# A change to a kernel

A Trainium2 kernel in raw Bass. Each change is traced through the code before it is run; then its result is given, and at the end why.

## The inputs

From the reference program:

~~~python
D_MODEL = 2048
BATCH = 1
SEQ = 256
DEPTH = 2
HEAD_DIM = 64
ATTN_WIDTH = D_MODEL // 2
N_Q_HEADS = ATTN_WIDTH // HEAD_DIM
N_KV_HEADS = N_Q_HEADS // 4
Q_PER_KV = N_Q_HEADS // N_KV_HEADS
KV_WIDTH = N_KV_HEADS * HEAD_DIM
WINDOW = 128
ATTN_BLOCK = 128
SSM_WIDTH = D_MODEL - ATTN_WIDTH
SSM_HEAD_DIM = 64
SSM_HEADS = SSM_WIDTH // SSM_HEAD_DIM
SSM_GROUPS = 4
HEADS_PER_GROUP = SSM_HEADS // SSM_GROUPS
D_STATE = 128
CONV_WIDTH = 4
CHUNK = 128
CONV_CH = SSM_WIDTH + 2 * SSM_GROUPS * D_STATE
MIX_WIDTH = ATTN_WIDTH + SSM_WIDTH
SPLIT_SIZES = (ATTN_WIDTH, KV_WIDTH, KV_WIDTH, SSM_WIDTH, CONV_CH, SSM_HEADS)
IN_PROJ_WIDTH = sum(SPLIT_SIZES)
SPLIT_POINTS = tuple(int(s) for s in np.cumsum(SPLIT_SIZES)[:-1])
D_FF = ((8 * D_MODEL // 3 + 255) // 256) * 256
EPS = 1e-6
DT_MIN = 0.001
DT_MAX = 0.1
kernel_name = 'hybrid_swa_sink_mamba2_parallel_heads'
_drawn_inputs = setup_inputs
def setup_inputs(seed: int = 0) -> dict:
    key = jax.random.key(seed)
    ks = jax.random.split(key, 20)
    f32 = jnp.float32
    def nrm(k, shape, scale):
        return jax.random.normal(k, shape, f32) * scale
    log_dt = jax.random.uniform(ks[9], (DEPTH, SSM_HEADS), f32,
                                float(np.log(DT_MIN)), float(np.log(DT_MAX)))
    dt0 = jnp.exp(log_dt)
    dt_bias = dt0 + jnp.log(-jnp.expm1(-dt0))
    return {
        'x': nrm(ks[0], (BATCH, SEQ, D_MODEL), 1.0),
        'attn_norm_w': 1.0 + nrm(ks[1], (DEPTH, D_MODEL), 0.02),
        'w_in': nrm(ks[2], (DEPTH, D_MODEL, IN_PROJ_WIDTH), D_MODEL ** -0.5),
        'q_norm_w': 1.0 + nrm(ks[3], (DEPTH, HEAD_DIM), 0.02),
        'k_norm_w': 1.0 + nrm(ks[4], (DEPTH, HEAD_DIM), 0.02),
        'sinks': nrm(ks[5], (DEPTH, N_Q_HEADS), 0.5),
        'conv_w': nrm(ks[6], (DEPTH, CONV_WIDTH, CONV_CH), CONV_WIDTH ** -0.5),
        'conv_b': nrm(ks[7], (DEPTH, CONV_CH), 0.02),
        'dt_bias': dt_bias,
        'a_log': jnp.log(jax.random.uniform(ks[8], (DEPTH, SSM_HEADS), f32, 1.0, 16.0)),
        'd_skip': 1.0 + nrm(ks[10], (DEPTH, SSM_HEADS), 0.1),
        'ssm_norm_w': 1.0 + nrm(ks[11], (DEPTH, SSM_WIDTH), 0.02),
        'w_out': nrm(ks[12], (DEPTH, MIX_WIDTH, D_MODEL), MIX_WIDTH ** -0.5),
        'ffn_norm_w': 1.0 + nrm(ks[13], (DEPTH, D_MODEL), 0.02),
        'w_gate': nrm(ks[14], (DEPTH, D_MODEL, D_FF), D_MODEL ** -0.5),
        'w_up': nrm(ks[15], (DEPTH, D_MODEL, D_FF), D_MODEL ** -0.5),
        'w_down': nrm(ks[16], (DEPTH, D_FF, D_MODEL), D_FF ** -0.5),
    }
def setup_inputs(seed=0):
    import zlib
    import numpy as np
    out = dict(_drawn_inputs(seed))
    spreads = {}
    factors = {'q_norm_w': 8.0,
     'k_norm_w': 8.0,
     'sinks': 87.978,
     'ssm_norm_w': 3.326,
     'ffn_norm_w': 3.181}
    for name, (base, spread) in spreads.items():
        noise = np.random.default_rng([zlib.crc32(name.encode()), seed]).standard_normal(out[name].shape)
        drawn = base * np.exp(spread * noise) if base else spread * noise
        out[name] = __import__('jax').numpy.asarray(drawn.astype(out[name].dtype))
    for name, factor in factors.items():
        out[name] = (out[name] * factor).astype(out[name].dtype)
    return out
~~~

## The kernel

This version passes the check below. Parts that the changes do not touch are left out, as marked.

~~~python
import math
from contextlib import ExitStack
import concourse.bass as bass
from concourse import mybir
ALU = mybir.AluOpType
ACT = mybir.ActivationFunctionType
F32 = mybir.dt.float32
F32R = mybir.dt.float32r
BF16 = mybir.dt.bfloat16
AX_X = mybir.AxisListType.X
P = 128
N = 512
HEAD = 64
Q_PER_KV = 4
CONV_W = 4
EPS = 1e-6
NEG = -1.0e30
RING = 4
WARM = 12
LEAD = 3
B_, C_ = 2, 3
def hybrid_decoder(nc, x, attn_norm_w, w_in, q_norm_w, k_norm_w, sinks, conv_w, conv_b, dt_bias, a_log,
                   d_skip, ssm_norm_w, w_out, ffn_norm_w, w_gate, w_up, w_down, out):
    DEPTH, D, _ = w_in.shape
    T = x.shape[1] // P
    TOK = T * P
    KT = D // P
    HQ = sinks.shape[1]
    HKV = HQ // Q_PER_KV
    HS = dt_bias.shape[1]
    GROUPS = 4
    HPG = HS // GROUPS
    GW = HPG * HEAD
    FF = w_gate.shape[2]
    FCH = FF // N
    DCH = D // N
    CT = N // P
    PPG = KT // 2
    assert T == 2 and KT == 16 and HQ == 16 and HS == 16 and FF == FCH * N and PPG % RING == 0
    KV_COL = HQ * HEAD
    Z_COL = KV_COL + 2 * HKV * HEAD
    XBC_COL = Z_COL + HS * HEAD
    DT_COL = XBC_COL + conv_b.shape[1]
    IN_COLS = [XBC_COL + N * j for j in range(4)] + [KV_COL, 0, N, Z_COL, Z_COL + N]
    G_IN = len(IN_COLS)
    OUT_ROWS = [0, 2, 4, 8, 10, 6, 12, 14]
    P_OUT = G_IN * PPG
    P_FF = P_OUT + DCH * PPG
    FT = FF // P
    PER_FF = 2 * PPG
    P_DOWN = P_FF + FCH * PER_FF
    DOWN = FT // 2
    PAIRS = P_DOWN + DCH * DOWN
    ALL = DEPTH * PAIRS
    GROUPS_ALL = G_IN + DCH + 2 * FCH + DCH
    def bank_of(layer, idx):
        return 2 * ((layer * GROUPS_ALL + idx) % 2)
    def in_bank(layer, g):
        return bank_of(layer, g)
    def out_bank(layer, n):
        return bank_of(layer, G_IN + n)
    def gate_bank(layer, c):
        return bank_of(layer, G_IN + DCH + 2 * c)
    def up_bank(layer, c):
        return bank_of(layer, G_IN + DCH + 2 * c + 1)
    def down_bank(layer, n):
        return bank_of(layer, G_IN + DCH + 2 * FCH + n)
    V_ATTN, V_FFN, V_SSM, V_CB, V_CW = 0, KT, 2 * KT, 2 * KT + 8, 2 * KT + 8 + 16
    V_Q = V_CW + CONV_W * 16
    V_K = V_Q + 1
    VROWS = V_K + 1
    SLOPES = [float(2.0 ** (-8.0 * (h + 1) / HQ)) for h in range(HQ)]
    ctx = ExitStack()
    with ctx:
        def sb(name, shape, dt=F32, align=32):
            return ctx.enter_context(nc.sbuf_tensor(name, shape, dt, align_bytes=align))
        def sem(name):
            return ctx.enter_context(nc.semaphore(name))
        ps = ctx.enter_context(nc.psum_tensor("ps", [P, 8, N], F32))
        raw = sb("raw", [P, RING, 2, N], F32, 512)
        w_hi = sb("w_hi", [P, RING, 2, N], F32R, 512)
        w_lo = sb("w_lo", [P, RING, 2, N], F32R, 512)
        xr = sb("xr", [P, T, D], F32, 512)
        ea = sb("ea", [P, HS])
        h_hi = sb("h_hi", [P, KT, TOK], F32R, 64)
        h_lo = sb("h_lo", [P, KT, TOK], F32R, 64)
        stage = sb("stage", [P, 2, T, N])
        ident = sb("ident", [P, P])
        identb = sb("identb", [P, P], BF16)
        tri = sb("tri", [P, P])
        ones = sb("ones", [P, P])
        maskb = sb("maskb", [P, HPG, P], BF16)
        dist = sb("dist", [P, 3 * P])
        MEANS = [D, HEAD, GW]
        numbers = sb("numbers", [P, 8])
        vrows = sb("vrows", [VROWS, P])
        vecs = sb("vecs", [P, VROWS])
        qw = sb("qw", [P, 1])
        dtb = sb("dtb", [P, HS])
        alog = sb("alog", [P, HS])
        dskip = sb("dskip", [P, HS])
        sink = sb("sink", [P, HQ])
        wdt = sb("wdt", [P, KT, HS])
        wdt_s = sb("wdt_s", [P, KT * 2 * HS + P - 2 * HS], F32R)
        wdt_parts = wdt_s[:, 0:KT * 2 * HS].rearrange("p (k a h) -> p k a h", a=2, h=HS)
        ssx = sb("ssx", [P, T, DCH])
        xsum = sb("xsum", [P, T])
        rsv = sb("rsv", [P, T])
        rs = sb("rs", [P, T])
        ssq = sb("ssq", [P, T, 8])
        rqv = sb("rqv", [P, T, 8])
        rq = sb("rq", [P, T, 8])
        ssg = sb("ssg", [P, 2, T, 2])
        rgv = sb("rgv", [P, T, 2])
        rg = sb("rg", [P, T, 2])
        rsb = sb("rsb", [P, TOK])
        dta_ = sb("dta", [P, T, HS])
        dt = sb("dt", [P, T, HS])
        cums = sb("cums", [P, 3, HS])
        ncum = sb("ncum", [P, T, HS])
        crest = sb("crest", [P, T, HS])
        PIECE = 32
        cpart = sb("cpart", [P, T, 4, PIECE], BF16)
        cumT = sb("cumT", [P, TOK], BF16)
        pick = sb("pick", [P, HS], BF16)
        togo = sb("togo", [P, HS])
        ecum = sb("ecum", [P, HS])
        dte = sb("dte", [P, HS])
        vaug = sb("vaug", [P, T, HKV, HEAD + 1])
        mx = sb("mx", [P, 4, 2, T])
        es = sb("es", [P, 2, 2, T])
        den = sb("den", [P, 2, 2, T])
        TILE = TOK * 4
        at_hi = (229344 - 2 * FT * TILE) // 1024 * 1024
        at_lo = at_hi + FT * TILE
        m_hi = f_hi = nc.alloc_sbuf_tensor_at("f_hi", [P, FT, TOK], F32R, offset=at_hi)
        m_lo = f_lo = nc.alloc_sbuf_tensor_at("f_lo", [P, FT, TOK], F32R, offset=at_lo)
        sp = nc.alloc_sbuf_tensor_at("sp", [P, 6, T, HS], F32, offset=at_lo + FT * TILE)
        dtx = nc.alloc_sbuf_tensor_at("dtx", [P, T, HS], F32, offset=at_lo + FT * TILE + 6 * T * HS * 4)
        free = {at_hi + KT * TILE: at_lo, at_lo + KT * TILE: at_lo + FT * TILE}
        def under(name, shape):
            size = 4 * math.prod(shape[1:])
            for at, end in free.items():
                if at + size <= end:
                    del free[at]
                    free[at + size] = end
                    return nc.alloc_sbuf_tensor_at(name, shape, F32, offset=at)
            raise ValueError(name)
        acc = under("acc", [P, CT, TOK])
        bt = under("bt", [P, GROUPS, TOK])
        ctm = under("ctm", [P, GROUPS, TOK])
        ys = under("ys", [P, T, HS * HEAD])
        kT = under("kT", [P, HKV, TOK])
        qT = under("qT", [P, HQ // 2, TOK])
        sc = under("sc", [P, 2, 2, 3 * P])
        decay = under("decay", [P, 2, HPG, P])
        pT = under("pT", [P, 2, 3 * P])
        btok = under("btok", [P, GROUPS, P])
        xdt = under("xdt", [P, 2, GW])
        dx = under("dx", [P, 2, GW])
        ao = under("ao", [P, 2, T, P])
        xde = under("xde", [P, GW])
        state = under("state", [P, GW])
        dtT = under("dtT", [P, TOK])
        raw_landed = [sem(f"raw_landed{i}") for i in range(RING)]
        hi_split = sem("hi_split")
        lo_split = sem("lo_split")
        pair_used = sem("pair_used")
        act_evac = sem("act_evac")
        mixed_added, down_added = sem("mixed_added"), sem("down_added")
        x_landed = [sem(f"x_landed{n}") for n in range(4)]
        rows_landed = sem("rows_landed")
        params_landed = sem("params_landed")
        set_up, ident_ready, const_ready = sem("set_up"), sem("ident_ready"), sem("const_ready")
        vec_psum, vec_ready = sem("vec_psum"), sem("vec_ready")
        xT_psum, h_hi_ready, h_lo_ready = sem("xT_psum"), sem("h_hi_ready"), sem("h_lo_ready")
        x_squares, x_sums, rs_ready = sem("x_squares"), sem("x_sums"), sem("rs_ready")
        wdt_hi_ready, wdt_lo_ready, dt_psum = sem("wdt_hi_ready"), sem("wdt_lo_ready"), sem("dt_psum")
        dtT_ready, dt_turned = sem("dtT_ready"), sem("dt_turned")
        cpart_ready, cumT_psum, cumT_ready = sem("cpart_ready"), sem("cumT_psum"), sem("cumT_ready")
# ... lines 181 to 199 left out
            def __init__(self, eng, s):
                self.eng, self.s, self.n = eng, s, 0
            def done(self, ins):
                self.n += 1
                ins.then_inc(self.s, 1)
                self.eng.wait_ge(self.s, self.n)
        def load_x(eng, n):
            cols = slice(n * N, (n + 1) * N)
            eng.dma_start(xr[:, :, cols], x[0, :, cols].rearrange("(t p) d -> p t d", p=P)).then_inc(x_landed[n], 16)
        block = ctx.enter_context(nc.Block())
        @block.sync
        def _(sp):
            load_x(sp, 0)
            def load_pair(slot, pair, source):
                sp.wait_ge(lo_split, pair + 1)
                sp.dma_start(raw[:, slot, :, :], source.rearrange("o (k p) n -> p (o k) n", p=P)) \
                    .then_inc(raw_landed[slot], 16)
            def load_rows(layer):
                one = slice(layer, layer + 1)
# ... lines 219 to 225 left out
                for at, src in ((V_Q, q_norm_w), (V_K, k_norm_w)):
                    sp.dma_start(vrows[at:at + 1, :].rearrange("o (w d) -> o w d", w=2),
                                 src[one, :].unsqueeze(1).broadcast_to([1, 2, HEAD])).then_inc(rows_landed, 16)
            def store(n):
                sp.wait_ge(down_added, (DEPTH - 1) * DCH + n + 1)
                sp.dma_start(out[0, :, n * N:(n + 1) * N].rearrange("(t p) d -> p t d", p=P),
                             xr[:, :, n * N:(n + 1) * N]).then_inc(stored, 16)
            def source(layer, p):
                one = slice(layer, layer + 1)
                if p < P_OUT:
                    w, r, col = w_in, 2 * (p % PPG), IN_COLS[p // PPG]
                elif p < P_FF:
                    w, r, col = w_out, OUT_ROWS[p % PPG], (p - P_OUT) // PPG * N
                elif p < P_DOWN:
                    c, q = (p - P_FF) // PER_FF, (p - P_FF) % PER_FF
                    w, r, col = (w_gate, w_up)[q // PPG], 2 * (q % PPG), c * N
                else:
                    n, q = (p - P_DOWN) // DOWN, (p - P_DOWN) % DOWN
                    w, r, col = w_down, 2 * q, n * N
                return w[one, r * P:(r + 2) * P, col:col + N]
            for layer in range(DEPTH):
                for p in range(PAIRS):
                    load_pair(p % RING, layer * PAIRS + p, source(layer, p))
                    if layer == 0 and p == 1:
                        load_rows(0)
                    if layer + 1 < DEPTH and p == P_DOWN - PER_FF:
                        load_rows(layer + 1)
                    if layer == DEPTH - 1 and p >= P_DOWN + DOWN and (p - P_DOWN) % DOWN == 8:
                        store((p - P_DOWN) // DOWN - 1)
            store(DCH - 1)
            sp.wait_ge(stored, DCH * 16)
        @block.gpsimd
        def _(pool):
            own = Steps(pool, pool_step)
            def once(ins, n=[0]):
                n[0] += 1
                ins.then_inc(set_up, 1)
                pool.wait_ge(set_up, n[0])
            for s, credit in ((lo_split, RING), (pair_used, RING)):
                pool.memset(numbers[:, 5:6], 0.0).then_inc(s, credit)
                once(pool.memset(numbers[:, 6:7], 0.0))
            once(pool.memset(ident[:, :], 0.0))
            once(pool.affine_select(out=ident[:, :], in_=ident[:, :], compare_op=ALU.not_equal, fill=1.0, base=0,
                                    pattern=[[-1, P]], channel_multiplier=1))
            pool.memset(numbers[:, 7:8], 0.0).then_inc(ident_ready, 1)
            once(pool.memset(ones[:, :], 1.0))
            once(pool.affine_select(out=tri[:, :], in_=ones[:, :], compare_op=ALU.is_ge, fill=0.0, base=0,
                                    pattern=[[1, P]], channel_multiplier=-1))
            once(pool.tensor_copy(identb[:, :], ident[:, :]))
            load_x(pool, 1)
            once(pool.memset(maskb[:, :, :], 0.0))
            once(pool.affine_select(out=maskb[:, :, :], in_=maskb[:, :, :], compare_op=ALU.is_ge, fill=NEG, base=0,
                                    pattern=[[0, HPG], [1, P]], channel_multiplier=-1))
            once(pool.iota(dist[:, 0:P], pattern=[[1, P]], base=0, channel_multiplier=-1,
                           allow_small_or_imprecise_dtypes=True))
            once(pool.iota(dist[:, P:3 * P], pattern=[[1, 2 * P]], base=-P, channel_multiplier=-1,
                           allow_small_or_imprecise_dtypes=True))
            once(pool.affine_select(out=dist[:, 0:P], in_=dist[:, 0:P], compare_op=ALU.is_ge, fill=NEG, base=0,
                                    pattern=[[-1, P]], channel_multiplier=1))
            once(pool.affine_select(out=dist[:, P:3 * P], in_=dist[:, P:3 * P], compare_op=ALU.is_ge, fill=NEG,
                                    base=P, pattern=[[-1, 2 * P]], channel_multiplier=1))
            once(pool.affine_select(out=dist[:, P:3 * P], in_=dist[:, P:3 * P], compare_op=ALU.is_gt, fill=NEG,
                                    base=0, pattern=[[1, 2 * P]], channel_multiplier=-1))
            for i, value in enumerate([1.0 / n for n in MEANS] + [EPS, -0.5]):
                once(pool.memset(numbers[:, i:i + 1], value))
            once(pool.memset(vaug[:, :, :, HEAD:HEAD + 1], 1.0))
            load_x(pool, 2)
            once(pool.memset(cpart[:, :, :, :], 0.0))
            once(pool.tensor_tensor(crest[:, 0, :], ident[:, 0:HS], ident[:, PIECE:PIECE + HS], ALU.add))
            once(pool.tensor_tensor(pick[:, :], crest[:, 0, :], ident[:, 2 * PIECE:2 * PIECE + HS], ALU.add))
            once(pool.memset(wdt_s[:, KT * 2 * HS:].bitcast(F32), 0.0))
            load_x(pool, 3)
            pool.memset(numbers[:, 7:8], 0.0).then_inc(const_ready, 1)
            for layer in range(DEPTH):
# ... lines 300 to 304 left out
                def power(out_, v, total, n, done):
                    def const(i):
                        c = numbers[:, i:i + 1]
                        return c.broadcast_to([P, v.shape[1]]) if len(v.shape) == 2 else \
                            c.unsqueeze(2).broadcast_to([P, v.shape[1], v.shape[2]])
                    own.done(pool.tensor_tensor(v, total, const(MEANS.index(n)), ALU.mult))
                    own.done(pool.tensor_tensor(v, v, const(3), ALU.add))
                    done(pool.tensor_tensor(out_, v, const(4), ALU.pow))
# ... lines 313 to 330 left out
                def scan_inputs(u):
# ... lines 332 to 334 left out
                    def spread(v):
                        return v.unsqueeze(2).broadcast_to([P, HPG, HEAD])
                    def heads(v):
                        return v.rearrange("p (h d) -> p h d", d=HEAD)
# ... lines 339 to 345 left out
                    x_in = heads(ys[:, c, cols])
                    pool.tensor_tensor(heads(xdt[:, b, :]), x_in, spread(dt[:, c, hs]), ALU.mult).then_inc(xdt_ready, 1)
                    if c == 0:
                        pool.tensor_tensor(heads(xde[:, :]), x_in, spread(dte[:, hs]), ALU.mult).then_inc(xdt_ready, 1)
# ... lines 350 to 376 left out
        def _(pe):
            def products(slot, pair, rows, bank, lhs_hi, lhs_lo, first, last):
                pe.wait_ge(lo_split, pair + (1 + RING))
                for k in range(2):
                    for lhs, w in ((lhs_hi, w_hi), (lhs_lo, w_hi), (lhs_hi, w_lo)):
                        for t in range(T):
                            done = nc.tensor.matmul(ps[:, bank + t, :], lhs[:, rows + k, t * P:(t + 1) * P],
                                                    w[:, slot, k, :],
                                                    start=(first and k == 0 and w is w_hi and lhs is lhs_hi),
                                                    stop=(last and k == 1 and w is w_lo))
                done.then_inc(pair_used, 1)
            def turned(bank, tiles, s, parts=1):
                for i, (at, src) in enumerate(tiles):
                    done = nc.tensor.transpose(ps[0:src.shape[1], bank + at // N, at % N:at % N + src.shape[0]],
                                               src, ident[0:src.shape[0], 0:src.shape[0]])
                    if (i + 1) % (len(tiles) // parts) == 0:
                        done.then_inc(s, 1)
            def chunk_tiles(v, n=CT):
                return [(m * TOK + t * P, v(t)[:, m * P:(m + 1) * P]) for m in range(n) for t in range(T)]
            def turn_x(layer, norm, n):
                if norm == 1:
                    pe.wait_ge(mixed_added, layer * DCH + (n + 1))
                elif layer == 0:
                    pe.wait_ge(x_landed[n], 16)
                else:
                    pe.wait_ge(down_added, (layer - 1) * DCH + (n + 1))
                if n >= 2:
                    pe.wait_ge(h_lo_ready, layer * 16 + (norm * 8 + 2 * (n - 1)))
                turned(4 + 2 * (n % 2), chunk_tiles(lambda t: xr[:, t, n * N:(n + 1) * N]), xT_psum, 2)
            def conv_in(layer, j):
                pe.wait_ge(act_evac, layer * G_IN + (j + 1))
                if j:
                    pe.wait_ge(tok_ready, layer * 3 + j)
                else:
                    pe.wait_ge(h_lo_ready, layer * 16 + 8)
                turned(4, chunk_tiles(lambda t: stage[:, j % 2, t, :]), ch_psum)
            def conv_out(layer, j):
                pe.wait_ge(silu_ready, layer * 4 + (j + 1))
                if j == B_:
                    tiles = [(g * P, bt[:, g, 0:P]) for g in range(GROUPS)]
                else:
                    tiles = [(t * N + m * P, acc[:, m, t * P:(t + 1) * P]) for t in range(T) for m in range(CT)]
                turned(4, tiles, tok_psum)
            def dt_products(layer):
                pe.wait_ge(wdt_lo_ready, layer + 1)
                for k in range(KT):
                    for h in (h_hi, h_lo):
                        done = nc.tensor.matmul(ps[:, 6, 0:TOK], wdt_s[:, k * 2 * HS:k * 2 * HS + P], h[:, k, :],
                                                start=(k == 0 and h is h_hi), stop=(k == KT - 1 and h is h_lo))
                done.then_inc(dt_psum, 1)
            def turn_dt(layer):
                pe.wait_ge(dtT_ready, layer + 1)
                turned(7, [(t * P, dtT[:, t * P:(t + 1) * P]) for t in range(T)], dt_turned)
            def cumulate(layer):
                pe.wait_ge(const_ready, 1)
                pe.wait_ge(dta_ready, layer * 2 + 2)
                for t in range(T):
                    nc.tensor.matmul(ps[:, 6, t * HS:(t + 1) * HS], tri[:, :], dta_[:, t, :], start=True, stop=True)
                nc.tensor.matmul(ps[:, 6, 2 * HS:3 * HS], ones[:, :], dta_[:, 0, :], start=True, stop=True) \
                    .then_inc(cum_psum, 1)
            def turn_cum(layer):
                pe.wait_ge(cpart_ready, layer + 1)
                for t in range(T):
                    last = nc.tensor.matmul(ps[:, 7, t * P:(t + 1) * P],
                                            cpart[:, t, :, :].rearrange("p a h -> p (a h)"), identb[:, :],
                                            start=True, stop=True)
                last.then_inc(cumT_psum, 1)
            def scan_a(layer, u):
                g, c = u // 2, u % 2
                if u == 0:
                    pe.wait_ge(silu_ready, layer * 4 + 4)
                    pe.wait_ge(cum_ready, layer + 1)
                    pe.wait_ge(cumT_ready, layer + 1)
                else:
                    pe.wait_ge(y_ready, layer * 8 + u)
                    pe.wait_ge(state_ready, layer * 4 + (u + 1) // 2)
                nc.tensor.matmul(ps[:, 6, :], identb[:, :], maskb[:, :, :].rearrange("p h l -> p (h l)"),
                                 start=True, stop=False, skip_group_check=True)
                for k in range(HPG):
                    h = g * HPG + k
                    nc.tensor.matmul(ps[:, 6, k * P:(k + 1) * P], pick[:, h:h + 1].broadcast_to([P, P]),
                                     cumT[:, c * P:(c + 1) * P], start=False, stop=(k == HPG - 1), skip_group_check=True)
                cols = slice(c * P, (c + 1) * P)
                nc.tensor.matmul(ps[:, 7, 0:P], bt[:, g, cols], ctm[:, g, cols], start=True, stop=True) \
                    .then_inc(seg_psum, 1)
            def scan_b(layer, u):
# ... lines 463 to 465 left out
                for k in range(HPG):
                    nc.tensor.matmul(ps[:, 7, 2 * P + k * HEAD:2 * P + (k + 1) * HEAD], decay[:, u % 2, k, :],
                                     xdt[:, u % 2, k * HEAD:(k + 1) * HEAD], start=True, stop=True)
                if c == 0:
                    if g == 0:
                        pe.wait_ge(tok_ready, layer * 3 + 3)
                    last = nc.tensor.matmul(ps[:, 6, 0:GW], btok[:, g, :], xde[:, :], start=True, stop=True)
                else:
                    pe.wait_ge(state_ready, layer * 4 + (g + 1))
# ... lines 475 to 504 left out
            def turn_p(layer, a):
                pe.wait_ge(p_ready, layer * 8 + (a + 1))
                if a == 1:
                    pe.wait_ge(qkT_ready, layer * 3 + 3)
                if a:
                    pe.wait_ge(pT_act, layer * 8 + a)
                    pe.wait_ge(pT_dve, layer * 8 + a)
                turned(4, [(half * N + i * P, sc[:, a % 2, half, i * P:(i + 1) * P])
                           for half in range(2) for i in range(3)], pT_psum)
            def weigh_v(layer, a):
# ... lines 515 to 522 left out
                for half in range(2):
                    o = [ps[:, 6, (half * T + t) * w:(half * T + t + 1) * w] for t in range(T)]
                    nc.tensor.matmul(o[0], pT[:, half, 0:P], vaug[:, 0, j, :], start=True, stop=True)
                    nc.tensor.matmul(o[1], pT[:, half, P:2 * P], vaug[:, 0, j, :], start=True, stop=False)
                    last = nc.tensor.matmul(o[1], pT[:, half, 2 * P:3 * P], vaug[:, 1, j, :], start=False, stop=True)
                last.then_inc(pv_psum, 1)
            def turn_ao(layer, a):
                pe.wait_ge(ao_ready, layer * 8 + (a + 1))
                if a >= 6:
                    pe.wait_ge(ma_lo, layer * 8 + a)
                turned(7, [(t * P, ao[:, a % 2, t, :]) for t in range(T)], aoT_psum)
            def turn_g(layer, z):
                pe.wait_ge(g_normed, layer * 4 + 2 * (z + 1))
                if z:
                    pe.wait_ge(mg_lo, layer * 4 + 2)
                turned(4, chunk_tiles(lambda t: ys[:, t, z * N:(z + 1) * N]), gT_psum, 2)
            def products_turned(slot, pair, rows, bank, first, last):
                pe.wait_ge(lo_split, pair + (1 + RING))
                for k in range(2):
                    for m in range(CT):
                        for h, w in ((h_hi, w_hi), (h_lo, w_hi), (h_hi, w_lo)):
                            done = nc.tensor.matmul(ps[:, bank + m // 2, m % 2 * TOK:(m % 2 + 1) * TOK],
                                                    w[:, slot, k, m * P:(m + 1) * P], h[:, rows + k, :],
                                                    start=(first and k == 0 and w is w_hi and h is h_hi and m % 2 == 0),
                                                    stop=(last and k == 1 and w is w_lo), skip_group_check=True)
                done.then_inc(pair_used, 1)
            def spread_rs(layer):
                pe.wait_ge(rs_ready, layer * 2 + 2)
                for t in range(T):
                    last = nc.tensor.transpose(ps[:, 6, t * P:(t + 1) * P], rs[:, t:t + 1].broadcast_to([P, P]),
                                               ident[:, :])
                last.then_inc(rsb_psum, 1)
            def turn_vecs(layer):
                pe.wait_ge(rows_landed, layer * 112 + 112)
                turned(6, [(0, vrows[:, :])], vec_psum)
            pe.wait_ge(ident_ready, 1)
            for _ in range(WARM):
                nc.tensor.matmul(ps[:, 5, 0:P], ident[:, :], ident[:, :], start=True, stop=True)
            for layer in range(DEPTH):
                base = layer * PAIRS
                if layer == 0:
                    turn_vecs(layer)
# ... lines 565 to 567 left out
                for g in range(G_IN):
# ... lines 569 to 574 left out
                    for q in range(PPG):
                        p = g * PPG + q
                        if g == 0:
                            pe.wait_ge(h_lo_ready, layer * 16 + (q + 1))
                        products(q % RING, base + p, 2 * q, in_bank(layer, g), h_hi, h_lo, q == 0, q == PPG - 1)
                        if layer == 0 and p in (0, 2):
                            turn_x(layer, 0, 2 + p // 2)
# ... lines 582 to 634 left out
                for c in range(FCH):
# ... lines 636 to 639 left out
                    for q in range(PPG):
                        if c == 0:
                            pe.wait_ge(h_lo_ready, layer * 16 + (8 + q + 1))
                        products_turned(q % RING, base + (P_FF + c * PER_FF + q), 2 * q, gate_bank(layer, c),
                                        q == 0, q == PPG - 1)
                        if c == 0 and q == 1:
# ... lines 646 to 650 left out
                    for q in range(PPG):
                        products_turned(q % RING, base + (P_FF + c * PER_FF + PPG + q), 2 * q, up_bank(layer, c),
                                        q == 0, q == PPG - 1)
                        if c == 0 and q == 0:
                            spread_rs(layer)
                for n in range(DCH):
# ... lines 657 to 662 left out
                    for q in range(DOWN):
                        if n == 0 and q % 2 == 0:
                            pe.wait_ge(ff_lo, layer * FCH + (q // 2 + 1))
                        products(q % RING if n % 2 == 0 else (q + 2) % RING, base + (P_DOWN + n * DOWN + q), 2 * q,
                                 down_bank(layer, n), f_hi, f_lo, q == 0, q == DOWN - 1)
                        if layer + 1 < DEPTH and n == 0 and q == 0:
                            turn_vecs(layer + 1)
                        if layer + 1 < DEPTH and n and q == 1:
                            if n == 2:
                                pe.wait_ge(vec_ready, layer + 2)
                            turn_x(layer + 1, 0, n - 1)
        @block.scalar
        def _(act):
            own = Steps(act, act_step)
            def split(pair):
                slot = pair % RING
                act.wait_ge(raw_landed[slot], 16 * (pair // RING + 1))
                act.wait_ge(pair_used, pair + 1)
                nc.scalar.copy(w_hi[:, slot, :, :], raw[:, slot, :, :]).then_inc(hi_split, 1)
            def turned_hi(dst, row, bank, vec, turned_, first, s):
                for b in range(2):
                    act.wait_ge(turned_, first + b)
                    for k in range(2):
                        m = 2 * b + k
                        last = nc.scalar.activation(dst[:, row + m, :], ps[:, bank + b, k * TOK:(k + 1) * TOK],
                                                    ACT.Copy, scale=vecs[:, vec + m:vec + m + 1])
                    last.then_inc(s, 1)
            def x_hi(layer, norm, n):
                turned_hi(h_hi, CT * n, 4 + 2 * (n % 2), (V_ATTN, V_FFN)[norm] + CT * n, xT_psum,
                          layer * 16 + (norm * 8 + 2 * n + 1), h_hi_ready)
            def squares(layer, out_, src, total, last=False):
                ins = nc.scalar.activation(out_, src, ACT.Square, accum_out=total)
                if last:
                    ins.then_inc(x_squares, 1)
                else:
                    own.done(ins)
            def x_square(layer, i):
                t, half = i // 2, i % 2
                for n in (2 * half, 2 * half + 1):
                    act.wait_ge(x_landed[n], 16)
                squares(layer, stage[:, 0].rearrange("p t n -> p (t n)"), xr[:, t, half * 2 * N:(half + 1) * 2 * N],
                        ssx[:, t, half:half + 1], i == 3)
            def x_chunk_squares(layer, norm, n):
                if norm:
                    act.wait_ge(mixed_added, layer * DCH + (n + 1))
                else:
                    act.wait_ge(down_added, (layer - 1) * DCH + (n + 1))
                for t in range(T):
                    squares(layer, stage[:, 0, t, :], xr[:, t, n * N:(n + 1) * N], ssx[:, t, n:n + 1],
                            n == DCH - 1 and t == T - 1)
            def evacuate(layer, g):
                act.wait_ge(pair_used, layer * PAIRS + ((g + 1) * PPG + RING))
                if g == 0:
                    act.wait_ge(rs_ready, layer * 2 + 1)
# ... lines 717 to 735 left out
            def silu(layer, j):
                act.wait_ge(conv_ready, layer * 4 + (j + 1))
                dst = bt if j == B_ else ctm if j == C_ else acc
                nc.scalar.activation(dst[:, :, :], acc[:, :, :], ACT.Silu).then_inc(silu_ready, 1)
            def to_tokens(layer, j):
                act.wait_ge(tok_psum, layer * 3 + (j + 1))
                if j == B_:
                    last = nc.scalar.copy(btok[:, :, :], ps[:, 4, :].rearrange("p (g s) -> p g s", g=GROUPS))
                else:
                    for t in range(T):
                        last = nc.scalar.copy(ys[:, t, j * N:(j + 1) * N], ps[:, 4 + t, :])
                last.then_inc(tok_ready, 1)
            def scale_qk(layer, k):
                act.wait_ge(qkT_psum, layer * 3 + (k + 1))
                for b in range(2):
                    dst = kT[:, 2 * b:2 * b + 2, :] if k == 0 else qT[:, 4 * (k - 1) + 2 * b:4 * (k - 1) + 2 * b + 2, :]
                    last = nc.scalar.activation(dst, ps[:, 4 + b, :].rearrange("p (a c) -> p a c", a=2), ACT.Copy,
                                                scale=vecs[:, V_K:V_K + 1] if k == 0 else qw[:, :])
                last.then_inc(qkT_ready, 1)
            def decays(layer, u):
                g, c = u // 2, u % 2
                act.wait_ge(seg_psum, layer * 8 + (u + 1))
                for k in range(HPG):
                    h = g * HPG + k
                    last = nc.scalar.activation(decay[:, u % 2, k, :], ps[:, 6, k * P:(k + 1) * P], ACT.Exp,
                                                bias=ncum[:, c, h:h + 1])
                last.then_inc(decay_ready, 1)
            def exps(layer, a):
                act.wait_ge(sc_ready, layer * 8 + (a + 1))
                for half in range(2):
                    for t in range(T):
                        v = sc[:, a % 2, half, t * P:(2 * t + 1) * P]
                        nc.scalar.activation(v, v, ACT.Exp, bias=mx[:, 2, half, t:t + 1])
                nc.scalar.activation(es[:, a % 2, :, :], mx[:, 3, :, :], ACT.Exp).then_inc(p_ready, 1)
            def p_out(layer, a):
                act.wait_ge(pT_psum, layer * 8 + (a + 1))
                nc.scalar.copy(pT[:, 0, :], ps[:, 4, 0:3 * P]).then_inc(pT_act, 1)
            def ao_hi(layer, a):
                act.wait_ge(aoT_psum, layer * 8 + (a + 1))
                nc.scalar.copy(m_hi[:, a, :], ps[:, 7, 0:TOK]).then_inc(ma_hi, 1)
            def gate_squares(layer, z):
                act.wait_ge(gated, layer * 2 + (z + 1))
                for t in range(T):
                    for g in range(2):
                        ins = nc.scalar.activation(stage[:, 1 - z, t, g * GW:(g + 1) * GW],
                                                   ys[:, t, z * N + g * GW:z * N + (g + 1) * GW], ACT.Square,
                                                   accum_out=ssg[:, z, t, g:g + 1])
                ins.then_inc(g_squares, 1)
            def g_hi(layer, z):
                turned_hi(m_hi, 8 + CT * z, 4, V_SSM + CT * z, gT_psum, layer * 4 + (2 * z + 1), mg_hi)
            def rsb_out(layer):
                act.wait_ge(rsb_psum, layer + 1)
                nc.scalar.copy(rsb[:, :], ps[:, 6, 0:TOK]).then_inc(rsb_ready, 1)
            def silu_gate(layer, c):
                act.wait_ge(gate_scaled, layer * FCH + c + 1)
                v = stage[:, 0].rearrange("p t n -> p (t n)")
                nc.scalar.activation(v, v, ACT.Silu).then_inc(gate_silu, 1)
            def ff_high(layer, c):
                act.wait_ge(ff_ready, layer * FCH + c + 1)
                nc.scalar.copy(f_hi[:, CT * c:CT * (c + 1), :],
                               stage[:, 1].rearrange("p t (a c) -> p (t a) c", a=2)).then_inc(ff_hi, 1)
# ... lines 797 to 806 left out
            for layer in range(DEPTH):
                base = layer * PAIRS
                for p in range(PAIRS):
# ... lines 810 to 818 left out
                    if p == 6:
                        act.wait_ge(params_landed, layer * 80 + 80)
                        nc.scalar.copy(wdt_parts[:, :, 0, :], wdt[:, :, :]).then_inc(wdt_hi_ready, 1)
                    if p % 8 == 7 and p < 63:
                        evacuate(layer, p // 8)
                    if p == 12:
                        act.wait_ge(dt_abs, layer + 1)
                        nc.scalar.activation(sp[:, 1, :, :], sp[:, 0, :, :], ACT.Exp, scale=-1.0)
                        nc.scalar.activation(ea[:, :], alog[:, :], ACT.Exp).then_inc(dt_exp, 1)
                    if p == 20:
                        act.wait_ge(cumT_psum, layer + 1)
                        nc.scalar.copy(cumT[:, :], ps[:, 7, 0:TOK]).then_inc(cumT_ready, 1)
                    if p == 19:
                        act.wait_ge(cum_ready, layer + 1)
# ... lines 833 to 840 left out
                    if 40 <= p < 56:
# ... lines 842 to 844 left out
                        elif u % 2 == 0:
                            act.wait_ge(y_psum, layer * 8 + (u + 1))
                            nc.scalar.copy(state[:, :], ps[:, 6, 0:GW]).then_inc(state_ready, 1)
                    if 57 <= p < 73 and p % 2:
                        exps(layer, (p - 57) // 2)
# ... lines 850 to 863 left out
                    if p in (82, 90, 98, 106):
                        x_chunk_squares(layer, 1, (p - 82) // 8)
                    if P_FF <= p < P_DOWN:
                        c, q = (p - P_FF) // PER_FF, (p - P_FF) % PER_FF
                        if c == 0 and q == PPG:
                            rsb_out(layer)
                        if q == (PPG + 2 if c == 0 else PPG):
                            silu_gate(layer, c)
                        if c and q == 0:
                            ff_high(layer, c - 1)
                    if p == P_DOWN:
                        ff_high(layer, FCH - 1)
                    if layer + 1 < DEPTH and p == P_DOWN + 1:
                        act.wait_ge(vec_psum, layer + 2)
                        own.done(nc.scalar.copy(vecs[:, :], ps[:, 6, 0:VROWS]))
                        nc.scalar.mul(qw[:, :], vecs[:, V_Q:V_Q + 1], HEAD ** -0.5).then_inc(vec_ready, 1)
                    if layer + 1 < DEPTH and p > P_DOWN + DOWN:
                        n, q = (p - P_DOWN) // DOWN - 1, (p - P_DOWN) % DOWN
                        if q == 1:
                            x_hi(layer + 1, 0, n)
                        if q == 2:
                            x_chunk_squares(layer + 1, 0, n)
        @block.vector
        def _(dve):
            own = Steps(dve, dve_step)
            v_ = nc.vector
            def split_lo(pair):
                slot = pair % RING
                dve.wait_ge(hi_split, pair + 1)
                v_.tensor_tensor(w_lo[:, slot, :, :], raw[:, slot, :, :], w_hi[:, slot, :, :].bitcast(F32),
                                 ALU.subtract).then_inc(lo_split, 1)
            def turned_lo(dst, hi, row, bank, vec, hi_ready, first, s):
                for b in range(2):
                    dve.wait_ge(hi_ready, first + b)
                    for k in range(2):
                        m = 2 * b + k
                        last = v_.scalar_tensor_tensor(dst[:, row + m, :], ps[:, bank + b, k * TOK:(k + 1) * TOK],
                                                       vecs[:, vec + m:vec + m + 1], hi[:, row + m, :].bitcast(F32),
                                                       ALU.mult, ALU.subtract)
                    last.then_inc(s, 1)
            def x_lo(layer, norm, n):
                turned_lo(h_lo, h_hi, CT * n, 4 + 2 * (n % 2), (V_ATTN, V_FFN)[norm] + CT * n, h_hi_ready,
                          layer * 16 + (norm * 8 + 2 * n + 1), h_lo_ready)
            def x_sum(layer, norm, n):
                dve.wait_ge(x_squares, layer * 2 + (norm + 1))
                v_.tensor_reduce(xsum[:, :], ssx[:, :, 0:n], AX_X, ALU.add).then_inc(x_sums, 1)
            def wdt_low(layer):
                dve.wait_ge(wdt_hi_ready, layer + 1)
                v_.tensor_tensor(wdt_parts[:, :, 1, :], wdt[:, :, :], wdt_parts[:, :, 0, :].bitcast(F32), ALU.subtract) \
                    .then_inc(wdt_lo_ready, 1)
            def dt_out(layer):
                dve.wait_ge(const_ready, 1)
                dve.wait_ge(dt_psum, layer + 1)
                v_.tensor_copy(dtT[:, :], ps[:, 6, 0:TOK]).then_inc(dtT_ready, 1)
            def dt_in(layer):
                dve.wait_ge(dt_turned, layer + 1)
# ... lines 920 to 947 left out
            def cum_out(layer):
                dve.wait_ge(cum_psum, layer + 1)
                own.done(v_.tensor_copy(cums[:, :, :], ps[:, 6, 0:3 * HS].rearrange("p (a h) -> p a h", a=3)))
                v_.tensor_scalar(ncum[:, :, :], cums[:, 0:2, :], -1.0, None, ALU.mult)
                v_.tensor_tensor(togo[:, :], cums[:, 2, :], cums[:, 0, :], ALU.subtract).then_inc(cum_ready, 1)
                own.done(v_.tensor_copy(cpart[:, :, 0, 0:HS], cums[:, 0:2, :]))
                own.done(v_.tensor_tensor(crest[:, :, :], cums[:, 0:2, :], cpart[:, :, 0, 0:HS], ALU.subtract))
                own.done(v_.tensor_copy(cpart[:, :, 1, 0:HS], crest[:, :, :]))
                v_.tensor_tensor(cpart[:, :, 2, 0:HS], crest[:, :, :], cpart[:, :, 1, 0:HS], ALU.subtract) \
                    .then_inc(cpart_ready, 1)
# ... lines 958 to 961 left out
                def tap(w):
                    at = V_CW + w * 16 + tile_
                    return vecs[:, at:at + 1]
# ... lines 965 to 973 left out
            def qk_sum(layer, k):
                dve.wait_ge(qk_squares, layer * 3 + (k + 1))
                if k:
                    dve.wait_ge(qk_scaled, layer * 3 + k)
                heads = HKV if k == 0 else 8
                for t in range(T):
                    last = v_.tensor_reduce(ssq[:, t, 0:heads], ps[:, in_bank(layer, 4 + k) + t, 0:heads * HEAD]
                                            .rearrange("p (h d) -> p h d", d=HEAD), AX_X, ALU.add)
                last.then_inc(qk_sums, 1)
            def mask_cb(layer, u):
                dve.wait_ge(decay_ready, layer * 8 + (u + 1))
                d = decay[:, u % 2, :, :]
                v_.tensor_tensor(d, d, ps[:, 7, 0:P].unsqueeze(1).broadcast_to([P, HPG, P]), ALU.mult) \
                    .then_inc(mt_ready, 1)
# ... lines 988 to 1015 left out
            def p_out(layer, a):
                dve.wait_ge(pT_psum, layer * 8 + (a + 1))
                v_.tensor_copy(pT[:, 1, :], ps[:, 5, 0:3 * P]).then_inc(pT_dve, 1)
# ... lines 1019 to 1028 left out
            def ao_lo(layer, a):
                dve.wait_ge(ma_hi, layer * 8 + (a + 1))
                v_.tensor_tensor(m_lo[:, a, :], ps[:, 7, 0:TOK], m_hi[:, a, :].bitcast(F32), ALU.subtract) \
                    .then_inc(ma_lo, 1)
            def g_lo(layer, z):
                turned_lo(m_lo, m_hi, 8 + CT * z, 4, V_SSM + CT * z, mg_hi, layer * 4 + (2 * z + 1), mg_lo)
            def add_mixed(layer, n):
                dve.wait_ge(pair_used, layer * PAIRS + (P_OUT + (n + 1) * PPG + RING))
                for t in range(T):
                    v = xr[:, t, n * N:(n + 1) * N]
                    last = v_.tensor_tensor(v, v, ps[:, out_bank(layer, n) + t, :], ALU.add)
                last.then_inc(mixed_added, 1)
            def add_down(layer, n):
                dve.wait_ge(pair_used, layer * PAIRS + (P_DOWN + (n + 1) * DOWN + RING))
                for t in range(T):
                    v = xr[:, t, n * N:(n + 1) * N]
                    last = v_.scalar_tensor_tensor(v, ps[:, down_bank(layer, n) + t, :], rs[:, t:t + 1], v,
                                                   ALU.mult, ALU.add)
                last.then_inc(down_added, 1)
            def by_tile(v):
                return v.rearrange("p b (a c) -> p (b a) c", a=2)
            def scale_gate(layer, c):
                if c == 0:
                    dve.wait_ge(rsb_ready, layer + 1)
                dve.wait_ge(pair_used, layer * PAIRS + (P_FF + c * PER_FF + PPG + RING))
                at = gate_bank(layer, c)
                v_.tensor_tensor(by_tile(stage[:, 0]), by_tile(ps[:, at:at + 2, :]),
                                 rsb[:, :].unsqueeze(1).broadcast_to([P, CT, TOK]), ALU.mult).then_inc(gate_scaled, 1)
            def form_ff(layer, c):
                dve.wait_ge(pair_used, layer * PAIRS + (P_FF + (c + 1) * PER_FF + RING))
                dve.wait_ge(gate_silu, layer * FCH + c + 1)
                at = up_bank(layer, c)
                v_.tensor_tensor(stage[:, 1], ps[:, at:at + 2, :], stage[:, 0], ALU.mult).then_inc(ff_ready, 1)
            def ff_low(layer, c):
                dve.wait_ge(ff_hi, layer * FCH + c + 1)
                tiles = slice(CT * c, CT * (c + 1))
                v_.tensor_tensor(f_lo[:, tiles, :], by_tile(stage[:, 1]), f_hi[:, tiles, :].bitcast(F32),
                                 ALU.subtract).then_inc(ff_lo, 1)
# ... lines 1067 to 1134 left out
_INS = ['x', 'attn_norm_w', 'w_in', 'q_norm_w', 'k_norm_w', 'sinks', 'conv_w', 'conv_b', 'dt_bias', 'a_log',
        'd_skip', 'ssm_norm_w', 'w_out', 'ffn_norm_w', 'w_gate', 'w_up', 'w_down']
def kernel(**inputs):
# ... lines 1138 to 1143 left out
    for name in _INS:
        a = _np.ascontiguousarray(inputs[name])
        arrays[f"in_{name}_dram"] = a
        args.append(nc.dram_tensor(f"in_{name}_dram", a.shape, _mybir.dt.from_np(a.dtype), kind="ExternalInput").ap())
    shape = inputs['x'].shape
    args.append(nc.dram_tensor("out_0_dram", shape, _mybir.dt.float32, kind="ExternalOutput").ap())
# ... lines 1150 to 1153 left out
~~~

## The check

Each version is built for the chip and then run in the instruction-level simulator with its race detector on. The run must end, and the outputs must be finite and agree with the reference within bounds. A version can fail by a data race, a semaphore race, a deadlock, NaN or inf, wrong values, a read of memory that it has not written, or a refusal by the build. The simulator fills memory that was never written with NaN and refuses most reads of bytes that still belong to an earlier tile. The race detector takes semaphore waits and drains, with what follows from them, as order. Queue order serves between TensorE's matmuls and transposes, except in the row-tile case below; on another engine it does not order a compute instruction's write after an earlier compute instruction's read, whatever the distance. It also counts as data races, when nothing orders them, two engines on one PSUM bank and 32-partition quadrant, reads included; two matmuls from different row tiles of one tiling mode into one bank and quadrant; and two Pool instructions in which different Q7 cores both read or both write the same 16 partitions, the cores being counted from each operand's start partition. A wait on an engine's compute instruction covers its earlier compute instructions. Most reads of SBUF or PSUM bytes last written under another tensor's name are refused, padding included.

## Change 1, to the kernel above

~~~diff
--- before.py
+++ after.py
@@ -53,6 +53,8 @@
     PAIRS = P_DOWN + DCH * DOWN
     ALL = DEPTH * PAIRS
     GROUPS_ALL = G_IN + DCH + 2 * FCH + DCH
+    def weights_stationary(p):
+        return P_FF <= p < P_DOWN
     def bank_of(layer, idx):
         return 2 * ((layer * GROUPS_ALL + idx) % 2)
     def in_bank(layer, g):
@@ -77,13 +79,21 @@
         def sem(name):
             return ctx.enter_context(nc.semaphore(name))
         ps = ctx.enter_context(nc.psum_tensor("ps", [P, 8, N], F32))
+        dta_ = nc.alloc_sbuf_tensor_at("dta", [P, T, HS], F32, offset=16512)
+        dt = nc.alloc_sbuf_tensor_at("dt", [P, T, HS], F32, offset=16512 + 128)
+        ncum = nc.alloc_sbuf_tensor_at("ncum", [P, T, HS], F32, offset=16512 + 256)
         raw = sb("raw", [P, RING, 2, N], F32, 512)
         w_hi = sb("w_hi", [P, RING, 2, N], F32R, 512)
-        w_lo = sb("w_lo", [P, RING, 2, N], F32R, 512)
-        xr = sb("xr", [P, T, D], F32, 512)
-        ea = sb("ea", [P, HS])
-        h_hi = sb("h_hi", [P, KT, TOK], F32R, 64)
-        h_lo = sb("h_lo", [P, KT, TOK], F32R, 64)
+        sb("w_gap", [P, 32])
+        w_lo = sb("w_lo", [P, RING, 2, N], F32R, 128)
+        sb("w_end", [P, 32])
+        w_hi_s = nc.alloc_sbuf_tensor_at("w_hi_s", [P, RING, 2, N], F32R, offset=33280 + 64)
+        w_lo_s = nc.alloc_sbuf_tensor_at("w_lo_s", [P, RING, 2, N], F32R, offset=33280 + RING * 2 * N * 4 + 128 + 64)
+        def split_buffers(p):
+            return (w_hi_s, w_lo_s) if weights_stationary(p) else (w_hi, w_lo)
+        xr = sb("xr", [P, T, D], F32, 128)
+        h_hi = sb("h_hi", [P, KT, TOK], F32R, 128)
+        h_lo = sb("h_lo", [P, KT, TOK], F32R, 128)
         stage = sb("stage", [P, 2, T, N])
         ident = sb("ident", [P, P])
         identb = sb("identb", [P, P], BF16)
@@ -114,10 +124,8 @@
         rgv = sb("rgv", [P, T, 2])
         rg = sb("rg", [P, T, 2])
         rsb = sb("rsb", [P, TOK])
-        dta_ = sb("dta", [P, T, HS])
-        dt = sb("dt", [P, T, HS])
+        ea = sb("ea", [P, HS])
         cums = sb("cums", [P, 3, HS])
-        ncum = sb("ncum", [P, T, HS])
         crest = sb("crest", [P, T, HS])
         PIECE = 32
         cpart = sb("cpart", [P, T, 4, PIECE], BF16)
@@ -540,11 +548,11 @@
                 pe.wait_ge(lo_split, pair + (1 + RING))
                 for k in range(2):
                     for m in range(CT):
-                        for h, w in ((h_hi, w_hi), (h_lo, w_hi), (h_hi, w_lo)):
+                        for h, w in ((h_hi, w_hi_s), (h_lo, w_hi_s), (h_hi, w_lo_s)):
                             done = nc.tensor.matmul(ps[:, bank + m // 2, m % 2 * TOK:(m % 2 + 1) * TOK],
                                                     w[:, slot, k, m * P:(m + 1) * P], h[:, rows + k, :],
-                                                    start=(first and k == 0 and w is w_hi and h is h_hi and m % 2 == 0),
-                                                    stop=(last and k == 1 and w is w_lo), skip_group_check=True)
+                                                    start=(first and k == 0 and w is w_hi_s and h is h_hi and m % 2 == 0),
+                                                    stop=(last and k == 1 and w is w_lo_s), skip_group_check=True)
                 done.then_inc(pair_used, 1)
             def spread_rs(layer):
                 pe.wait_ge(rs_ready, layer * 2 + 2)
@@ -678,7 +686,7 @@
                 slot = pair % RING
                 act.wait_ge(raw_landed[slot], 16 * (pair // RING + 1))
                 act.wait_ge(pair_used, pair + 1)
-                nc.scalar.copy(w_hi[:, slot, :, :], raw[:, slot, :, :]).then_inc(hi_split, 1)
+                nc.scalar.copy(split_buffers(pair % PAIRS)[0][:, slot, :, :], raw[:, slot, :, :]).then_inc(hi_split, 1)
             def turned_hi(dst, row, bank, vec, turned_, first, s):
                 for b in range(2):
                     act.wait_ge(turned_, first + b)
@@ -890,7 +898,8 @@
             def split_lo(pair):
                 slot = pair % RING
                 dve.wait_ge(hi_split, pair + 1)
-                v_.tensor_tensor(w_lo[:, slot, :, :], raw[:, slot, :, :], w_hi[:, slot, :, :].bitcast(F32),
+                hi, lo = split_buffers(pair % PAIRS)
+                v_.tensor_tensor(lo[:, slot, :, :], raw[:, slot, :, :], hi[:, slot, :, :].bitcast(F32),
                                  ALU.subtract).then_inc(lo_split, 1)
             def turned_lo(dst, hi, row, bank, vec, hi_ready, first, s):
                 for b in range(2):
~~~

### Trace

1. The hunks in order.
- `weights_stationary(p)` is new and true for `P_FF <= p < P_DOWN`.
- `dta_`, `dt`, `ncum` move to fixed SBUF bytes 16512, 16640 and 16768.
- The weight buffers gain pads `w_gap` and `w_end`, and `w_lo` takes 128-byte alignment. `w_hi_s` and `w_lo_s` are placed at fixed offsets and picked by `split_buffers`. `xr`, `h_hi`, `h_lo` take 128-byte alignment, and `ea` leaves its place.
- `ea` comes back after `rsb`; the old `dta_`, `dt`, `ncum` lines go.
- `products_turned` reads `w_hi_s` and `w_lo_s`, and its flags compare with those names.
- ACT `split` writes the chosen high buffer.
- DVE `split_lo` reads the chosen high buffer and writes the chosen low one.
- No wait or increment is added or removed.

2. Numbers. D=2048 gives KT=16, PPG=8, DCH=4. IN_COLS has 9 entries, so P_OUT=72 and P_FF=72+32=104. 8·2048//3 is 5461, which rounds up to FF=5632, so FCH=11 and P_DOWN=104+11·16=280. FT=44 and DOWN=22, so PAIRS=280+88=368. With RING=4, pairs 104, 280 and 368 all fall in slot 0.

3. Is the layout as the constants claim? The literal 33280 is 16896+16384, so it presumes `raw` at 16896, a multiple of 512. `raw` has 4·2·512·4=16384 bytes, so `w_hi` is [33280,49664). `w_gap` takes 128 bytes to 49792, and `w_lo` is [49792,66176) at a multiple of 128. `w_end` reaches 66304. `w_hi_s` is [33344,49728), inside `w_hi` plus `w_gap`. `w_lo_s` starts at 33280+16384+128+64=49856 and ends at 66240, inside `w_lo` plus `w_end`. High and low never touch each other, and `xr` at 66304 is clear of both.

4. Do the three small tensors fit below `raw`? Each is 2·16·4=128 bytes, so they cover [16512,16896) and end exactly where `raw` starts. What lies under 16512 is not printed, but they do not reach below it. Each has one name throughout, so the name rule is not provoked. Their element alignment is good.

5. Is there still room under `at_hi`? Before, `xr` started at 66048, ended at 82432, and `ea` took 64 bytes, so `h_hi` started at 82496. After, `xr` spans 66304 to 82688 and `h_hi` starts there, 192 bytes later. Further up, three 128-byte tensors are gone and `ea` adds 64, a change of −320. The net is −128 bytes, so the stack does not grow.

6. Are the new operands legal? They are F32R with the same shapes as the old ones, at 4-byte multiples, on full partitions. ACT and DVE may write SBUF and TensorE may read it. In `products_turned` each tuple now holds `w_hi_s` twice and `w_lo_s` once, so `w is w_hi_s` and `w is w_lo_s` give the same start and stop flags as before. The PSUM banks are unchanged.

7. Are writer and reader names paired? `split(pair)` picks by `pair % PAIRS`, so pairs 104 to 279 of each layer go to the `_s` buffers. `products_turned` is called with `base + (P_FF + c*PER_FF + q)` and the same plus PPG, which are exactly 104 to 279. `products` serves 0 to 103 and 280 to 367 with `w_hi` and `w_lo`. The pairing holds in both layers.

8. What does the slot handshake guarantee? A slot has 2·512·4=4096 bytes. ACT runs `act.wait_ge(pair_used, pair + 1)`, and `pair_used` starts with a credit of RING=4. The value pair+1 therefore means that pairs up to pair−4 are consumed. For pair 0 it is met by the credit. For pair 50 it needs 51, that is, pairs up to 46. For pair 104 it needs 105: 101 pairs done, numbers 0 to 100. Pair 101 may be unread.

9. Does that suffice when the buffers are shifted by 64 bytes? Relative to 33280, `w_hi` slot s is [4096s, 4096s+4096) and `w_hi_s` slot s is [4096s+64, 4096s+4160). Writing pair 104 into `w_hi_s` slot 0 covers [64,4160). Its last 64 bytes, [4096,4160), are the first 16 columns of k=0 in `w_hi` slot 1. Slot 1 holds pair 101, since 101%4=1. The matmuls `products(...)` for pair 101 read `w_hi[:, 1, 0, :]`, those bytes included.

10. Is the ACT write ordered after those reads by anything else? `hi_split` and `lo_split` order producer to consumer on the weight buffers. `raw_landed[0]` shows the DMA of pair 104, which waited for `lo_split` 105, meaning low splits up to pair 100; it says nothing of PE's reads of pair 101. `x_chunk_squares` at p=98 waits for `mixed_added` 3, which comes from `pair_used` at P_OUT+24+RING, pairs up to 95. The next one, at p=106, would cover pair 103. The ACT loop lines that call `split`, 810 to 818, are left out; if they split at p or a LEAD of 3 ahead, pair 104 comes before p=106. The calls of `x_hi` for the second norm are left out too. The function's own wait reaches only pair 100.

11. The low half has the same trouble. `split_lo(104)` waits for `hi_split` 105 and writes `w_lo_s` slot 0, whose last 64 bytes are the first 64 of `w_lo` slot 1. PE's third product of pair 101, k=0, reads them. `hi_split` 105 inherits only ACT's knowledge of pair 100.

12. The next pairs. Pair 105 in `w_hi_s` slot 1 touches the head of `w_hi` slot 2, pair 102, while its wait covers up to 101. Pair 106 in slot 2 touches the head of slot 3, pair 103, with a wait up to 102. Pair 107 in slot 3 spills into `w_gap`, which nobody reads. Inside the region, pair 108 in slot 0 spills to [4096,4160), but `w_hi_s` slot 1 begins at 4160, so a middle trip is clean.

13. The way back at P_DOWN=280. Pair 280 writes `w_hi` slot 0, [0,4096), over `w_hi_s` slot 0, pair 276, which is consumed by the wait for 281. Pair 281 writes [4096,8192) over the tail of 276 and most of 277; its wait covers 277. Here the spill points at older pairs, so this transition closes. Every slot is rewritten in full before it is read, so the name is right as well. The layer wrap, pair 367 to 368, stays in `w_hi`.

14. What shows at pair 104? ACT may write [4096,4160) while PE has yet to read or is reading pair 101. That is an unordered write and read of one range by two engines. If the write lands first, PE would read bytes last written under `w_hi_s` through `w_hi`, but that depends on timing. The missing order exists on any timing, unless a left-out wait supplies it.

15. Weighing. The space, operands, flags and the return transition hold. The entry to the FFN pairs overwrites the heads of slots 1 to 3 up to one pair too early, on both ACT and DVE, in both layers. A race report is the likeliest first failure. A refused read under the other name ranks second, and wrong values after it.

Verdict before the run: it fails with a data race (chance of passing: 6 in 100).

### Result

The version failed with a data race.

~~~text
RaceCondition: Single-core race (core 0)
WRITE(w_hi_s_52) without proper synchronization with prior op READ(w_hi) which is DVE instruction #366, but this WRITE is only synchronized with DVE instructions through #361.
Prior Instruction I-20623 : DVE TensorTensor wait:S[hi_split]>=102 out=[dt.float32r@w_lo_set+1024:[[4096, 128], [1, 1024]]] in=[dt.float32@raw_set+1024:[[4096, 128], [1, 1024]], dt.float32@w_hi_set+1024:[[4096, 128], [1, 1024]]] op=AluOpType.subtract  update:S[lo_split]++1
Current Instruction I-17599 : ACT TensorCopy wait:S[pair_used]>=105 out=[dt.float32r@w_hi_s_52_set:[[4096, 128], [1, 1024]]] in=[dt.float32@raw_set:[[4096, 128], [1, 1024]]]  update:S[hi_split]++1
~~~

## Trying a fix

Step 9 found this overlap. Here ACT's `pair_used` >= 105 write is pair 104; the prior DVE read, after `hi_split` >= 102, is `split_lo(101)` on `w_hi` slot 1. Entry pairs 104 to 106 need one more consumed pair; PE's count also carries DVE's `lo_split`.

~~~diff
--- before.py
+++ after.py
@@ -686,5 +686,5 @@
                 slot = pair % RING
                 act.wait_ge(raw_landed[slot], 16 * (pair // RING + 1))
-                act.wait_ge(pair_used, pair + 1)
+                act.wait_ge(pair_used, pair + (2 if P_FF <= pair % PAIRS < P_FF + RING - 1 else 1))
                 nc.scalar.copy(split_buffers(pair % PAIRS)[0][:, slot, :, :], raw[:, slot, :, :]).then_inc(hi_split, 1)
             def turned_hi(dst, row, bank, vec, turned_, first, s):
~~~

Pair 104 now waits for 106, hence for PE and DVE on pair 101; pairs 105 and 106 cover 102 and 103. `hi_split` passes that order to the low writes, and layer 1 gets the same. No bytes or increments change. The risk is a deadlock if a left-out PE step before pair 103 needs later ACT or DVE work. The `evacuate` calls already wait for pair p at step p, so that is unlikely. Chance of passing: 86 in 100.

The patched version passed the check.

The run confirms that one more consumed pair at 104 to 106 clears the reported race, the other overlaps of the entry and, in this run, the feared deadlock; it was not run on a chip. The patch cures the fault and adds no order beyond the spill's need. It gives up one pair of split-ahead there. The low writes inherit the wait through `hi_split`, so no other printed place needs mending.

## Why change 1 failed

The rule comes from the code: a wait that frees one slot permits a write only over bytes whose earlier readers that wait covers. Before the change every pair used the same disjoint 4096-byte slots, so `act.wait_ge(pair_used, pair + 1)` was enough.

A chip is exposed too (not run). The engines run independently, as the Trainium skill's architecture page says, so ACT could replace the first 16 columns of pair 101's high part before DVE or TensorE reads them.

The trace in hindsight. Steps 8, 9 and 12 hold and decided the case. Steps 9 and 10 weighed the ACT write against the TensorE matmuls of pair 101; the message names another reader of the same bytes, DVE's `split_lo(101)`, which the trace did not examine. One wait covers both readers, because PE counts a pair only after its low split. Step 10 left open whether unprinted ACT lines add an order; the first run settled that for the DVE read. Step 13's clean return agrees with the patched version, which passed without an added wait there.

To carry over. When a second view of a ring buffer is shifted by a few bytes, check that each slot's shifted range stays inside the slot that the wait frees. If it spills onto bytes that may still hold an unread pair, as at the switch from one view to the other, list every reader of those bytes, including the engine that computes the low part, and make the wait cover that pair too. A spill over a pair that the wait already covers, as on the way back, needs nothing more.
